# Transformer layer: feed-forward, mixer, cross-attention, feed-forward, final norm

A Trainium2 kernel in Tile, and a series of changes to it. Each change is traced through the code, then its result is given.

Weights stream from HBM in units of four 128 x 512 blocks into `raw` tiles, are split into a high and a low F32R part by ScalarE and VectorE, with a share of some low parts on GpSimd, and are multiplied on TensorE as three products per pair of parts. For chosen pairs of k-tiles `split_seven`, `Sums.make` and `seven` use a scheme of seven products in place of eight; other pairs go through plain units. `Stream` lists units and the operations that follow them, where `after` counts the units that must pass before an operation is placed. Tiles come from pools in which a tag has a fixed number of slots, and each phase opens its own scope pool, so dependencies between tiles and slot releases order the engines. `in_turn` and `among_weights` also keep the ScalarE and VectorE work on weights in the order of the code.

## The inputs

The reference program's inputs, by name, type and shape:

~~~text
x: float32 [1, 256, 2048]
mem: float32 [1, 256, 2048]
ffn1_norm: float32 [1, 2048]
ffn1_w_gate: float32 [1, 2048, 5632]
ffn1_w_up: float32 [1, 2048, 5632]
ffn1_w_down: float32 [1, 5632, 2048]
mix_norm: float32 [1, 2048]
w_in: float32 [1, 2048, 4112]
pool_w: float32 [1, 4, 256, 256]
pool_scale: float32 [1, 1024]
gla_w_a2: float32 [1, 16, 512]
gla_b_a: float32 [1, 512]
gla_head_norm: float32 [1, 1024]
w_out: float32 [1, 2048, 2048]
xattn_norm: float32 [1, 2048]
mem_norm: float32 [1, 2048]
xattn_w_q: float32 [1, 2048, 2048]
xattn_w_kv: float32 [1, 2048, 4096]
xattn_w_o: float32 [1, 2048, 2048]
ffn2_norm: float32 [1, 2048]
ffn2_w_gate: float32 [1, 2048, 5632]
ffn2_w_up: float32 [1, 2048, 5632]
ffn2_w_down: float32 [1, 5632, 2048]
final_norm: float32 [2048]
~~~

## The kernel

This version passes the check below. Parts that the changes do not touch are left out, as marked.

~~~python
from contextlib import ExitStack
import concourse.bass as bass
import concourse.tile as tile
from concourse import mybir
from concourse.masks import make_identity
F32 = mybir.dt.float32
F32R = mybir.dt.float32r
AF = mybir.ActivationFunctionType
ALU = mybir.AluOpType
AX = mybir.AxisListType
PSUM = bass.MemoryType.PSUM
P = 128
D = 2048
S = 256
M = 256
FF = 5632
KT = D // P
NB = 512
CH = 64
H = 4
DK = 128
DV = 256
EPS = 1e-6
XHD = D // H
WINDOWS = (2, 4, 8, 16)
PAD = 16
G_FFN1, G_MIX, G_X, G_MEM, G_FFN2, G_PS, G_HN, G_BA, G_END = 0, 16, 32, 48, 64, 80, 88, 96, 100
class Stream:
    AHEAD = 2
    RAW = 3
    FIRST = 4
    def __init__(self):
        self.items = []
        self.units = []
        self.pending = []
        self.behind = set()
    def _flush(self):
        due = [f for n, f in self.pending if n <= 0]
        self.pending = [(n, f) for n, f in self.pending if n > 0]
        self.items += [(None, f) for f in due]
    def op(self, f, after=0):
        self.pending.append((after, f))
        self._flush()
    def unit(self, load, f, split=None):
        self.items.append((len(self.units), f))
        self.units.append((load, split))
        self.pending = [(n - 1, h) for n, h in self.pending]
        self._flush()
    def clump_behind(self, at):
        return at + 1 < len(self.items) and getattr(self.items[at + 1][1], "clump", False)
# ... lines 51 to 76 left out
def build(ctx, tc, I, out):
    nc = tc.nc
    st = Stream()
    head = ctx.enter_context(tc.tile_pool(name="head", bufs=1))
    main = ctx.enter_context(tc.tile_pool(name="main", bufs=1))
    wpool = ctx.enter_context(tc.tile_pool(name="wpool", bufs=1))
    const = ctx.enter_context(tc.tile_pool(name="const", bufs=1))
    tmp = ctx.enter_context(tc.tile_pool(name="tmp", bufs=1))
    psum = ctx.enter_context(tc.tile_pool(name="psum", bufs=4, space=PSUM))
    scope = {"stack": None}
    def open_scope(name, shared=None):
        def f():
            scope["shared"] = shared or {}
            scope["stack"] = ExitStack()
            scope["pool"] = scope["stack"].enter_context(
                tc.tile_pool(name=name, bufs=1, reuse_waits="tile")
            )
        return f
    def shared_tile(tag, n, dt, name, bufs):
        homes = scope["shared"].get(tag)
        if homes:
            homes.append(homes.pop(0))
            tag, size, bufs = homes[-1]
        else:
            size = n
        return scope["pool"].tile([P, size], dt, tag=tag, name=name, bufs=bufs)[:, :n]
    def close_scope():
        scope["stack"].close()
        scope["stack"] = None
    def ptile(name):
        return psum.tile([P, 2, NB], F32, tag="ps", name=name)
    def four(ps):
        return ps.rearrange("p a (b c) -> p (a b) c", c=S)
    cnt = [0]
    def uid(s):
        cnt[0] += 1
        return f"{s}{cnt[0]}"
    def ctile():
        return scope["pool"].tile([P, 2, S], F32, tag="c", name=uid("c"), bufs=2)
    def ttile():
        return shared_tile("t", 2 * S, F32, uid("t"), 3).rearrange("p (a b) -> p a b", a=2)
    LINE = 32
    def whole_lines(pool, shape, dt, tag, name, bufs=1):
# ... lines 120 to 122 left out
        t = pool.tile([shape[0], -(-n // LINE) * LINE], dt, tag=tag, name=name, bufs=bufs)[:, :n]
# ... lines 124 to 128 left out
    def ctl(name, shape):
        return whole_lines(const, shape, F32, name, name)
    ident = head.tile([P, P], F32, tag="ident", name="ident")
    make_identity(nc, ident)
    ones = const.tile([P, P], F32, tag="ones", name="ones")
# ... lines 134 to 143 left out
    dram = ctx.enter_context(tc.tile_pool(name="dram", bufs=1, space=bass.MemoryType.DRAM))
    X = [dram.tile([S, 2 * NB], F32, tag=f"X{b}", name=f"X{b}") for b in range(2)]
    xs = main.tile([P, KT, 2, S], F32R, tag="xs", name="xs")
    ys = main.tile([P, KT, 2, S], F32R, tag="ys", name="ys")
    def gcol(i):
        return gains[:, i : i + 1]
    def bc(r, n=2):
        return r.unsqueeze(1).to_broadcast([P, n, r.shape[1]])
    def f32(ap):
        return ap.bitcast(F32)
    def spare_transposes(n):
        ps = ptile(uid("pwarm"))
        for _ in range(n):
            nc.tensor.transpose(ps[:, 0, :P], ident, ident)
    def rsqrt(dst, sums, n, w):
        v, r = chain[:, 0, :w], chain[:, 1, :w]
        nc.vector.tensor_scalar(
# ... lines 161 to 172 left out
    def diagonal(col):
        d = scope["pool"].tile([P, P], F32, tag="diag", name=uid("diag"), bufs=4)
        nc.vector.tensor_scalar_mul(d, ident, col)
        return d
    def spread(ps, t, d):
        nc.tensor.matmul(ps[:, t * P : (t + 1) * P], ones, d, start=True, stop=True)
    def split_scaled(dst, kt, src, scale):
        hi = nc.scalar.activation(dst[:, kt, 0, :], src, AF.Copy, scale=scale)
        return hi, low_scaled(dst, kt, src, scale)
    def low_scaled(dst, kt, src, scale):
        return nc.vector.scalar_tensor_tensor(
            out=dst[:, kt, 1, :], in0=src, scalar=scale, in1=f32(dst[:, kt, 0, :]),
            op0=ALU.mult, op1=ALU.subtract,
        )
    def split_four(dst, kt, v, gain):
        for j in range(4):
            hi = nc.scalar.activation(
                dst[:, kt + j, 0, :], v[:, j, :], AF.Copy, scale=gcol(gain + kt + j)
            )
        for j in range(4):
            lo = low_scaled(dst, kt + j, v[:, j, :], gcol(gain + kt + j))
        return hi, lo
    latest = {}
    def in_turn(engine, f):
        if engine in latest:
            with tc.issue_after(latest[engine].ins):
                latest[engine] = f()
        else:
            latest[engine] = f()
    def behind_weights(f):
        with tc.issue_after(latest["vector"].ins), tc.issue_after(latest["scalar"].ins):
            return f()
    def among_weights(f):
        scalar, vector = behind_weights(f)
        latest["vector"] = vector
        if scalar is not None:
            latest["scalar"] = scalar
    def split_weights(hi, lo, src):
        in_turn("scalar", lambda: nc.scalar.copy(hi, src))
        in_turn("vector", lambda: nc.vector.tensor_tensor(
            out=lo, in0=src, in1=f32(hi), op=ALU.subtract
        ))
    def split(hi, lo, src):
        high = nc.scalar.copy(hi, src)
        return high, nc.vector.tensor_tensor(out=lo, in0=src, in1=f32(hi), op=ALU.subtract)
    def split_pair(dst, kt, src):
        split(dst[:, kt : kt + 2, 0, :], dst[:, kt : kt + 2, 1, :], src)
    def row_squares(src, c):
        for h in range(2):
            j = tmp.tile([P, S], mybir.dt.bfloat16, tag="q", name=uid("q"))
            nc.scalar.activation(j, src[h], AF.Square, accum_out=ss[:, h, c : c + 1])
    diag, rows = {}, {}
    def finish_norm(n, spread_too=True):
        nc.vector.tensor_reduce(out=sums, in_=ss[:, :, :n], axis=AX.X, op=ALU.add)
        done = rsqrt(Rcol, sums, D, 2)
        if spread_too:
            diag["R"] = [diagonal(Rcol[:, t : t + 1]) for t in range(2)]
        return done
    def spread_norm():
# ... lines 232 to 234 left out
        R = rows["R"] = scope["pool"].tile([P, S], F32, tag="R", name=uid("R"))
        nc.vector.tensor_copy(R, ps[:, 0, :S])
    def joined(ps, dst, scale=None, first=False):
        c = ctile()
        nc.scalar.copy(c, ps[:, :, S:])
# ... lines 240 to 242 left out
        if scale is not None:
            nc.vector.tensor_tensor(out=dst, in0=dst, in1=bc(scale), op=ALU.mult)
    def block_a(srcs, act, evict, delays=(0, 1)):
        n_k = 4 * len(srcs)
        held = {}
        def unit(gi):
            def fn(wh, wl):
# ... lines 250 to 252 left out
                for kk in range(4):
# ... lines 254 to 256 left out
                    for n in range(4):
# ... lines 258 to 263 left out
                        for i, (o, w, x) in enumerate(parts):
                            nc.tensor.matmul(
                                o, w, x, start=k == 0 and i == 0, stop=last and i == 1
                            )
            return fn
        for gi, src in enumerate(srcs):
            st.unit(src, unit(gi))
        for p in range(2):
            st.op(lambda p=p: evict(p, held["ps"][p]), delays[p])
    def products(ps, act, k, h, wh, wl, first, last):
        tok = slice(h * P, (h + 1) * P)
        parts = [(act[:, k, 0, tok], wh), (act[:, k, 0, tok], wl), (act[:, k, 1, tok], wh)]
        for i, (a, w) in enumerate(parts):
            nc.tensor.matmul(ps, a, w, start=first and i == 0, stop=last and i == 2)
    def block_t(srcs, act, evict, delays=(0, 0), amid=None):
        n_k = 2 * len(srcs)
        held = {}
        def unit(gi):
            def fn(wh, wl):
                if gi == 0:
                    held["ps"] = [ptile(uid("pt")) for _ in range(2)]
                wh, wl = (w.rearrange("p (k j n) -> p k j n", j=2, n=NB) for w in (wh, wl))
                quarters = [(j, kk) for j in range(2) for kk in range(2)]
                if amid is not None and gi == 0:
                    quarters.sort(key=lambda q: q[1])
                for n, (j, kk) in enumerate(quarters):
                    if amid is not None and n == (1 if gi else 3):
                        amid(gi)
                    k = 2 * gi + kk
                    for h in range(2):
                        products(held["ps"][j][:, h, :], act, k, h, wh[:, kk, j], wl[:, kk, j],
                                 k == 0, k == n_k - 1)
            return fn
        for gi, src in enumerate(srcs):
            st.unit(src, unit(gi))
        for j in range(2):
            st.op(lambda j=j: evict(j, held["ps"][j]), delays[j])
    def jtile():
        return tmp.tile([P, NB], F32, tag="j", name=uid("j"))
    class Sums:
        def __init__(self, name, act, pairs, over, room):
            self.name, self.act, self.pairs, self.over = name, act, pairs, over
            self.room, self.where = room, {}
        def make(self, g):
            act, i = self.act, self.pairs.index(g)
            n = 3 if self.over else 4
            if i == 0 or i >= self.room:
                room, tag = (self.room, self.name) if i == 0 else (1, f"{self.name}{i}")
                t = scope["pool"].tile([P, room * 6 * P], F32R, tag=tag, name=uid(tag))
                held = min(len(self.pairs), self.room) if i == 0 else 1
                t = t[:, : held * 2 * n * P].rearrange("p (g a n s) -> p g a n s", a=2, n=n, s=P)
                self.where.update({i + k: t[:, k] for k in range(held)})
            own = self.where[i]
            a, k = jtile(), slice(2 * g, 2 * g + 2)
            nc.vector.tensor_tensor(
                out=a.rearrange("p (k s) -> p k s", k=2), in0=f32(act[:, k, 0, :]),
                in1=f32(act[:, k, 1, :]), op=ALU.add,
            )
            a = a.rearrange("p (n s) -> p n s", n=4)
            p11, p21, p12, p22 = (a[:, m] for m in range(4))
            nc.vector.tensor_tensor(out=p11, in0=p11, in1=p21, op=ALU.subtract)
            nc.vector.tensor_tensor(out=p21, in0=p22, in1=p21, op=ALU.subtract)
            nc.vector.scalar_tensor_tensor(
                out=p22, in0=p11, scalar=-1.0, in1=p22, op0=ALU.mult, op1=ALU.subtract
            )
            added = nc.vector.tensor_tensor(out=p12, in0=p12, in1=p22, op=ALU.add)
            split(own[:, 0], own[:, 1], a[:, 4 - n :])
            if self.over:
                split(act[:, 2 * g, 0, P:], act[:, 2 * g, 1, P:], p11)
            return None, added
        def parts(self, g):
            i, n = self.pairs.index(g), 3 if self.over else 4
            t = [[self.where[i][:, p, m] for p in range(2)] for m in range(n)]
            return [[self.act[:, 2 * g, p, P:] for p in range(2)]] + t if self.over else t
    SHARE = 768
    def low_parts(lo, src, hi, shared):
        n = lo.shape[1] - (SHARE if shared else 0)
        in_turn("vector", lambda: nc.vector.tensor_tensor(
            out=lo[:, :n], in0=src[:, :n], in1=f32(hi[:, :n]), op=ALU.subtract
        ))
        if shared:
            rest = nc.gpsimd.tensor_tensor(
                out=lo[:, n:], in0=src[:, n:], in1=f32(hi[:, n:]), op=ALU.subtract
            )
            tc.add_manual_dep(
                rest.ins, latest["vector"].ins.name,
                mybir.DependencyInfo(mybir.DependencyClass.Sync, mybir.DependencyReason.DATA),
                reason="between VectorE's sums",
            )
    def clump(f):
        f.clump = True
        return f
    def split_seven(u, raw, shared):
        w = raw.rearrange("p (b n) -> p b n", n=NB)
        th, tl = (
            wpool.tile([P, 4 * NB], F32R, tag=n, name=f"{n}{u}", bufs=st.AHEAD + 1)
            for n in ("wh", "wl")
        )
        rh, rl = (shared_tile(n, 3 * NB, F32R, f"{n}{u}", 2) for n in ("xh", "xl"))
        split_weights(rh, rl, raw[:, NB:])
        for o, a, b in (
            (w[:, 1::-1], w[:, 1:3], w[:, 0:1].to_broadcast([P, 2, NB])),
            (w[:, 2], w[:, 1], w[:, 2]),
            (w[:, 3], w[:, 2], w[:, 3]),
        ):
            in_turn("vector", lambda: nc.vector.tensor_tensor(out=o, in0=a, in1=b, op=ALU.add))
        for c in (slice(0, 2 * NB), slice(2 * NB, 4 * NB)):
            in_turn("scalar", lambda: nc.scalar.copy(th[:, c], raw[:, c]))
        for c in (slice(0, 2 * NB), slice(2 * NB, 4 * NB)):
            low_parts(tl[:, c], raw[:, c], th[:, c], shared and c.start)
        return [[x.rearrange("p (b n) -> p b n", n=NB) for x in (th, tl, rh, rl)]], None
    def seven(banks, act, sums, g, fresh, ends, weights, order):
        th, tl, rh, rl = weights
        k0, k1, lo, hi = 2 * g, 2 * g + 1, slice(0, P), slice(P, S)
        a11, a12, a22 = ([act[:, k, p, t] for p in range(2)] for k, t in ((k0, lo), (k1, lo), (k1, hi)))
        s3, n1, n4, s2 = sums.parts(g)
        table = {
            "P1": (a11, rh[:, 0], rl[:, 0]), "P3": (n4, rh[:, 1], rl[:, 1]),
            "P2": (a12, rh[:, 2], rl[:, 2]), "P5": (n1, th[:, 1], tl[:, 1]),
            "P7": (s3, th[:, 0], tl[:, 0]), "P6": (s2, th[:, 2], tl[:, 2]),
            "P4": (a22, th[:, 3], tl[:, 3]),
        }
        for n in order:
            (a, b), wh, wl = table[n]
            for j, (x, w) in enumerate(((a, wh), (a, wl), (b, wh))):
                nc.tensor.matmul(
                    banks[n], x, w, start=n in fresh and j == 0, stop=n in ends and j == 2
                )
    def parts_tile():
        return scope["pool"].tile([P, 4, NB], F32, tag="sg", name=uid("sg"), bufs=2)
    def block_s(srcs, act, sums, order, evict, merge=None, sevens=None, late=0, home=parts_tile,
                more=False):
        sevens = [g for g in order if g in (sevens or sums.pairs)]
        held, seen = {"banks": {}}, set()
        def banks(*names):
# ... lines 399 to 402 left out
        def open_whole():
            if "ps" not in held:
                c = banks("P2", "P4")
                held["ps"] = (banks("P3", "P0"), c)
        def open_parts():
            held["parts"] = (banks("P1", "P6"), banks("P7", "P5"))
        names = {(1, 0): "P2", (1, 1): "P4", (0, 0): "P3", (0, 1): "P0"}
        def unit_s(g):
            def fn(weights):
                if g == sevens[0]:
                    open_parts()
                open_whole()
                fresh = {f"P{i}" for i in range(1, 8)} - seen
                seen.update(fresh)
                ends = ("P1", "P5", "P6", "P7") if g == sevens[-1] else ()
                if "P1" in fresh:
                    order = ("P1", "P7", "P5", "P6", "P2", "P3", "P4")
                elif merge:
                    order = ("P1", "P2", "P4", "P3", "P5", "P6", "P7")
                else:
                    order = ("P1", "P2", "P3", "P7", "P5", "P6", "P4")
                seven(held["banks"], act, sums, g, fresh, ends, weights, order)
            return fn
        def unit_p(g):
# ... lines 427 to 466 left out
        for j in (1, 0):
            f = lambda j=j: join(j)
            st.op(f if merge else clump(f))
    def block_b(srcs, act, evict, delay=0):
        n_k = 4 * len(srcs)
        held = {}
# ... lines 473 to 486 left out
    def wload(dst, w, k0, n, n0, cols=NB):
        nc.sync.dma_start(
            dst, w[k0 * P : (k0 + n) * P, n0 : n0 + cols].rearrange("(k p) n -> p k n", p=P)
        )
    def wblock(w, n0, k0=0, nk=KT):
        def src(k):
            return lambda raw: wload(raw.rearrange("p (k n) -> p k n", n=NB), w, k, 4, n0)
        return [src(k0 + k) for k in range(0, nk, 4)]
    loaded = []
    def wwide(w, n0, k0=0, nk=KT):
        def src(k):
            def load(raw):
                raw = raw.rearrange("p (k n) -> p k n", n=2 * NB)
                if len(loaded) < 3:
                    for kk in range(2):
                        parts = (0, NB) if not loaded else (0,)
                        for c in parts:
                            n = 2 * NB // len(parts)
                            wload(raw[:, kk : kk + 1, c : c + n], w, k + kk, 1, n0 + c, n)
                else:
                    wload(raw, w, k, 2, n0, 2 * NB)
                next(first_loads, None)
                loaded.append(1)
            return load
        return [src(k0 + k) for k in range(0, nk, 2)]
    def wtwo(wa, wb, n0, k0=0, nk=KT):
        def src(k):
            def load(raw):
                raw = raw.rearrange("p (k j n) -> p k j n", j=2, n=NB)
                for j, w in enumerate((wa, wb)):
                    wload(raw[:, :, j, :], w, k, 2, n0)
            return load
        return [src(k0 + k) for k in range(0, nk, 2)]
    def gain_columns(names, queue):
        t = rows["gain"] = scope["pool"].tile([P, P], F32, tag="gain", name=uid("gain"), bufs=2)
# ... lines 522 to 533 left out
    def x_tile(b):
        xrows[b] = scope["pool"].tile([P, 2, 2 * NB], F32, tag="sg", name=uid("x"), bufs=2)
        return xrows[b]
# ... lines 537 to 545 left out
    def first_load_order():
        for c in range(1, 8):
            load_x(c)
            yield
    first_loads = first_load_order()
    def x_cols(c, n):
        b = c // (2 * NB)
        return xrows[b][:, :, c - b * 2 * NB : c - b * 2 * NB + n]
# ... lines 554 to 565 left out
    def amid_first(u):
        for c in ((1,), (2,), (3, 4))[u] if u < 3 else (u + 2,):
            if c < 8:
                x_chunk(c)
    def x_squares(c):
        with tc.issue_after(rows["parts", c, 1][0].ins):
            row_squares([x_cols(c * S, S)[:, h] for h in range(2)], c)
# ... lines 573 to 585 left out
    def store_x(b):
        for h in range(2):
            nc.sync.dma_start(X[b][h * P : (h + 1) * P, :], xrows[b][:, h])
    def residual(scale, b, last=1):
        def evict(j, ps):
            x = x_cols((2 * b + j) * NB, NB)
            nc.vector.scalar_tensor_tensor(
                out=x, in0=ps, scalar=scale, in1=x, op0=ALU.mult, op1=ALU.add
            )
            if j == last:
                store_x(b)
        return evict
    def early_parts(scale, b):
        def merge(minus, plus):
            for j, e, s in ((1, plus, scale), (0, minus, -scale)):
                x = x_cols((2 * b + j) * NB, NB)
                nc.vector.scalar_tensor_tensor(
# ... lines 603 to 613 left out
    def fold(c, gain):
        v = four(ptile(uid("px")))
        x = x_cols(c * NB, NB)
        for j in range(4):
            for h in range(2):
                nc.tensor.transpose(
                    v[:, j, h * P : (h + 1) * P], x[:, h, j * P : (j + 1) * P], ident
                )
        def parts():
            return split_four(xs, 4 * c, v, gain)
        among_weights(parts) if c >= 2 else parts()
        for h in range(2):
            q = tmp.tile([P, NB], F32, tag="j", name=uid("j"))
            nc.scalar.activation(q, x[:, h], AF.Square, accum_out=ss[:, h, c : c + 1])
    class IntoX:
        def __init__(self, pairs, after, orders, sevens, over=True):
            self.sums = Sums("ye", ys, pairs, over, 2)
            self.after, self.orders, self.sevens = after, orders, sevens
        def make_sums(self, after=None):
            for g, n in zip(self.sums.pairs, after or self.after):
                st.op(lambda g=g: among_weights(lambda: self.sums.make(g)), n)
    WHOLE = IntoX((0, 4), (2, 5), ((1, 2, 3, 5, 0, 6, 4, 7), (1, 2, 0, 3, 4, 5, 6, 7)),
                  ((0, 4), (0, 4)))
    OUTPUT = IntoX((0, 4), (0, 4), ((1, 2, 3, 5, 0, 6, 4, 7), (1, 2, 0, 3, 4, 5, 6, 7)),
                   ((0, 4), (0, 4)))
    REST = IntoX((0,), (2,), ((1, 2, 3, 4, 0, 5), None), ((0,), ()), False)
    END = IntoX((0,), None, None, None)
    def into_x(w, act, scale, gain=None, k0=0, nk=KT, spread_too=True, src=None, way=OUTPUT):
        for b in range(2):
            st.op(lambda b=b: fetch_x(b, src), 2)
            cols = wwide(w, b * 2 * NB, k0, nk)
            if way.sevens[b]:
                block_s(cols, act, way.sums, way.orders[b], residual(scale, b, 0),
                        early_parts(scale, b), way.sevens[b])
            else:
                block_t(cols, act, residual(scale, b))
            if gain is not None:
                for j in range(2):
                    st.op(lambda c=2 * b + j: fold(c, gain), 1)
        if gain is not None:
            st.op(lambda: finish_norm(4, spread_too), 2)
            if spread_too:
                st.op(spread_norm, 3)
    FF_PARTS = ((0, 4), (4, 4), (8, 3))
    PAIRS, ORDER = (0, 2, 4, 6), (0, 1, 2, 3, 4, 6, 5, 7)
    CLEAR = 7
    def ffn(wg, wu, wd, down, amid=None, end=None):
        gate = {}
        x_sums = Sums("xe", xs, PAIRS, True, 4)
        def hidden():
            e = scope["pool"].tile([P, 4, NB], F32, tag="sg", name=uid("sg"), bufs=2)
            return {0: e[:, 2:4], 1: e[:, 0:2]}
        def ev_gate(j, c, fresh):
            if fresh and fresh == 1 + j:
                gate["new"] = hidden()
            g = gate["new"][j] if fresh else c
            gate[j] = g
            for h in range(2):
                nc.scalar.activation(g[:, h, :], c[:, h, :], AF.Silu, scale=Rcol[:, h : h + 1])
        def late_up(held, j, c):
            behind_weights(lambda: ev_up(j, c, held))
        def ev_up(j, c, held=gate):
            g = held[j]
            for h in range(2):
                nc.vector.scalar_tensor_tensor(
                    out=g[:, h, :], in0=c[:, h, :], scalar=Rcol[:, h : h + 1], in1=g[:, h, :],
                    op0=ALU.mult, op1=ALU.mult,
                )
        def turn(g, k, queued=False):
            v = rows_turned(g)
            parts = lambda: split(ys[:, k : k + 4, 0, :], ys[:, k : k + 4, 1, :], v)
            among_weights(parts) if queued else parts()
        for i, g in enumerate(PAIRS):
            st.op(lambda g=g: among_weights(lambda: x_sums.make(g)), (2, 4, 6, 8)[i])
        for lo, n in FF_PARTS:
            whole = n == KT // 4
            for b in range(0, n - 1, 2):
                n0 = (lo + b) * NB
                if lo == b == 0:
                    block_t(wwide(wg, n0), xs, lambda j, ps: ev_gate(j, ps, 1), amid=amid)
                else:
                    block_s(wwide(wg, n0), xs, x_sums, ORDER, lambda j, c: ev_gate(j, c, 0))
                held, up = {}, {}
                into_down = whole and b
                if into_down:
                    st.behind.add(len(st.units) - 1)
# ... lines 700 to 726 left out
    def first_factor():
        nc.scalar.activation(chain[:, 1, 0:2], invc[:, 0:2], AF.Sqrt)
        done = finish_norm(8, False)
        return nc.scalar.activation(sums, Rcol, AF.Silu), done
    st.op(lambda: among_weights(first_factor), 6)
    st.op(more_gains, 14)
    st.op(lambda: turn_gains(G_MIX, G_END), 35)
    def down_first(wd, k0, nk, last, way):
        way.make_sums()
        into_x(wd, ys, 0.5, G_MIX if last else None, k0, nk, src=None if k0 else I["x"][0],
               way=way)
# ... lines 738 to 743 left out
    def mt(name, shape, tag=None, bufs=1):
        t = whole_lines(scope["pool"], shape, F32, tag or name, uid(name), bufs)
        mix[name] = t
        return t
# ... lines 748 to 756 left out
    def m4():
        return scope["pool"].tile([P, 2 * 2 * (S + PAD)], F32, tag="m4", name=uid("m4"), bufs=3)
    def as_pad(t):
        return t[:, : 2 * (S + PAD)].rearrange("p (a b) -> p a b", a=2)
    def as_four(t):
        return t[:, : 4 * S].rearrange("p (a b) -> p a b", a=4)
    def ev_pool(b):
        def evict(p, ps):
            g = 2 * b + p
            w = WINDOWS[g]
            u, s0, s1 = (as_pad(m4()) for _ in range(3))
            L = S + PAD
            nc.gpsimd.memset(u[:, :, :PAD], 0.0)
            joined(ps, u[:, :, PAD:], rows["R"])
            src, dst, other, n = u, s0, s1, 1
            while n < w:
                lo = 2 * n - 1
                nc.vector.tensor_tensor(
                    out=dst[:, :, lo:L], in0=src[:, :, lo:L], in1=src[:, :, lo - n : L - n], op=ALU.add
                )
                src, dst, other, n = dst, other, dst, 2 * n
            nc.vector.scalar_tensor_tensor(
                out=src[:, :, PAD : PAD + w - 1], in0=src[:, :, PAD : PAD + w - 1], scalar=float(w),
                in1=bc(invc[:, : w - 1]), op0=ALU.mult, op1=ALU.mult,
            )
            nc.vector.scalar_tensor_tensor(
                out=src[:, :, PAD:], in0=src[:, :, PAD:], scalar=1.0 / w, in1=u[:, :, PAD:],
                op0=ALU.mult, op1=ALU.subtract,
            )
            split_pair(ys, 8 + 2 * g, src[:, :, PAD:])
        return evict
    def load_pool(raw):
        nc.sync.dma_start(
            raw.rearrange("p (g t d) -> p g t d", g=4, t=2),
            I["pool_w"][0].rearrange("g (t p) d -> p g t d", p=P),
        )
# ... lines 793 to 806 left out
    def pool_out(g):
        for dt in range(2):
            split_scaled(ys, 2 * g + dt, mix["pp", g][:, dt, :], gcol(G_PS + 2 * g + dt))
    def load_a(raw):
        nc.sync.dma_start(
            raw[:, : KT * 16].rearrange("p (k c) -> p k c", c=16),
            w_in[:, 8 * NB :].rearrange("(k p) c -> p k c", p=P),
        )
    def split_a(w, raw):
        src = raw[:, : KT * 16].rearrange("p (k c) -> p k c", c=16)
        v = w.rearrange("p (k c) -> p k c", c=P)
# ... lines 818 to 834 left out
    def decay():
# ... lines 836 to 855 left out
        E = mt("E", [P, 4 * 4])
# ... lines 857 to 866 left out
        F = mt("F", [P, 3, 4])
# ... lines 868 to 895 left out
        def evict(ps):
            if b == 0:
                mt("v", [P, 2, 2 * NB])
                s = mt("ST", [P, 2, S])
                nc.gpsimd.memset(s[64:128, 0, 0:CH], 0.0)
                nc.gpsimd.memset(s[64:128, 1, 2 * CH : 3 * CH], 0.0)
            for h in range(2):
                nc.scalar.activation(
                    mix["v"][:, h, b * NB : (b + 1) * NB], ps[:, h, :], AF.Copy, scale=Rcol[:, h : h + 1]
                )
        return evict
    def scores(h):
# ... lines 908 to 910 left out
        QD = m4()
# ... lines 912 to 948 left out
    def head_squares(h):
        sq = mix["osq", h]
        nc.vector.tensor_tensor(out=sq[:, 0, :], in0=sq[:, 0, :], in1=sq[:, 1, :], op=ALU.add)
    def head_norms(b):
        pn = ptile(uid("pn"))
        for i in range(2):
            sq = mix["osq", 2 * b + i]
            for t in range(2):
                nc.tensor.matmul(
                    pn[:, 0, 2 * i + t : 2 * i + t + 1], sq[:, 0, t * P : (t + 1) * P],
                    ones[:, 0:1], start=True, stop=True,
                )
        r = mt("r", [P, 4])
# ... lines 962 to 970 left out
    def ev_g(b):
        def evict(p, ps):
            h = 2 * b + p
            t = ttile()
            joined(ps, t, rows["R"], b == 0)
            nc.scalar.activation(t, t, AF.Silu)
            for vt in range(2):
                nc.vector.scalar_tensor_tensor(
                    out=t[:, vt, :], in0=mix["oz", b][:, 2 * p + vt, :], scalar=gcol(G_HN + 2 * h + vt),
                    in1=t[:, vt, :], op0=ALU.mult, op1=ALU.mult,
                )
            split_pair(ys, 8 + 2 * h, t)
        return evict
    for b in range(2):
        block_b(wblock(w_in, (4 + b) * NB), xs, ev_v(b))
        for i in range(2):
            h = 2 * b + i
# ... lines 988 to 991 left out
        st.op(lambda b=b: head_norms(b), 5 - 2 * b)
        st.op(lambda b=b: head_scale(b), 6 - b)
    block_a(wblock(w_in, 6 * NB), xs, ev_g(0), (0, 0))
    block_a(wblock(w_in, 7 * NB), xs, ev_g(1))
    st.op(close_scope, 1)
    OUT_HOMES = {"T": [("kv", D, 2)], "xh": [("kv", D, 2), ("att", 3 * NB, 2)],
                 "xl": [("att", 3 * NB, 2), ("PT", D, 1)]}
    Q_HOMES = {"T": [("sg", D, 2)], "xh": [("att", 3 * NB, 2)],
               "xl": [("PT", D, 1), ("att", 3 * NB, 2)]}
    KV_HOMES = {"T": [("sg", D, 2)], "xh": [("att", 3 * NB, 2)], "xl": [("att", 3 * NB, 2)]}
    def homes(of):
        return lambda: scope.update(shared={tag: list(of[tag]) for tag in of})
    st.op(open_scope("s_x"), 1)
    st.op(homes(OUT_HOMES), 1)
    xa = {}
    def xt(name, shape, dt=F32, tag=None, bufs=1):
        t = whole_lines(scope["pool"], shape, dt, tag or name, uid(name), bufs)
        xa[name] = t
        return t
    def mem_in():
        for h in range(2):
            t = xt(f"mem{h}", [P, D], tag="kv", bufs=2)
            nc.sync.dma_start(t, I["mem"][0, h * P : (h + 1) * P, :])
    def mem_squares(lo, hi):
        for c in range(lo, hi):
            row_squares([xa[f"mem{h}"][:, c * S : (c + 1) * S] for h in range(2)], c)
    def mem_norm():
        nc.vector.tensor_reduce(out=sums, in_=ss, axis=AX.X, op=ALU.add)
        rsqrt(Rm, sums, D, 2)
        for h in range(2):
            nc.vector.tensor_scalar_mul(xa[f"mem{h}"], xa[f"mem{h}"], Rm[:, h : h + 1])
    def mem_fold(c):
        v = four(ptile(uid("tm")))
        for j in range(4):
            for h in range(2):
                nc.tensor.transpose(
                    v[:, j, h * P : (h + 1) * P],
                    xa[f"mem{h}"][:, c * NB + j * P : c * NB + (j + 1) * P], ident,
                )
        split_four(xs, 4 * c, v, G_MEM)
    OUTPUT.make_sums((1, 4))
    into_x(I["w_out"][0], ys, 1.0, G_X, spread_too=False)
    st.op(homes(Q_HOMES))
    st.op(mem_in, 2)
    for c in range(4):
        st.op(lambda c=c: behind_weights(lambda: mem_squares(2 * c, 2 * c + 2)), c + 3)
    st.op(lambda: behind_weights(mem_norm), 7)
    w_q, w_kv, w_o = I["xattn_w_q"][0], I["xattn_w_kv"][0], I["xattn_w_o"][0]
    q_sums, Q_ORDER = Sums("ye", xs, (4, 5), True, 2), ((0, 1, 2, 3, 6, 4, 5, 7),
                                                        (0, 1, 4, 2, 5, 3, 6, 7))
    Q_SEVENS = ((4,), (4, 5))
    kv_sums, KV_ORDER = Sums("ye", xs, (0, 4), True, 2), (1, 5, 2, 0, 3, 6, 4, 7)
    held = {}
    def ev_Q(b):
        def evict(j, c):
            for h in range(2):
                nc.scalar.activation(c[:, h, :], c[:, h, :], AF.Copy, scale=Rcol[:, h : h + 1])
            held["Q", b, j] = c
        return evict
    def turn_Q(b, j):
        k = 8 * b + 4 * j
        split(ys[:, k : k + 4, 0, :], ys[:, k : k + 4, 1, :], rows_turned(held["Q", b, j]))
    def turn_K(h):
        v = rows_turned(held["K", h])
        K = xa["K", h] = xt("K", [P, 4, 2, M], F32R, tag="kv", bufs=2)
        split(K[:, :, 0, :], K[:, :, 1, :], v)
    def ev_V(b):
        def evict(j, c):
            V = xa["V", 2 * b + j] = xt("V", [P, 2, 2, XHD], F32R, tag="kv", bufs=2)
            split(V[:, :, 0, :], V[:, :, 1, :], c)
        return evict
    def logits(h):
        ps = ptile(uid("pl"))
        for t in range(2):
            tok = slice(t * P, (t + 1) * P)
            parts = [(d, a, b) for d in range(4) for a, b in ((0, 0), (0, 1), (1, 0))]
            for i, (d, a, b) in enumerate(parts):
                nc.tensor.matmul(
                    ps[:, t, :M], ys[:, 4 * h + d, a, tok], xa["K", h][:, d, b, :],
                    start=i == 0, stop=i == 11,
                )
        scale = XHD ** -0.5
        nm, sm = xt("nm", [P, 2], bufs=2), xt("sm", [P, 2], bufs=2)
        nc.vector.tensor_reduce(out=nm, in_=ps[:, :, :M], axis=AX.X, op=ALU.max)
        nc.vector.tensor_scalar_mul(nm, nm, -scale)
        pr = xa["P", h] = xt("P", [P, 2, M], bufs=2)
        for t in range(2):
            nc.scalar.activation(
                pr[:, t, :], ps[:, t, :M], AF.Exp, scale=scale, bias=nm[:, t : t + 1],
                accum_out=sm[:, t : t + 1],
            )
        nc.vector.reciprocal(out=sm, in_=sm)
        for t in range(2):
            nc.vector.tensor_scalar_mul(pr[:, t, :], pr[:, t, :], sm[:, t : t + 1])
    def probs(h):
        ps = ptile(uid("pt"))
        for mtile in range(2):
            for t in range(2):
                nc.tensor.transpose(
                    ps[:, mtile, t * P : (t + 1) * P], xa["P", h][:, t, mtile * P : (mtile + 1) * P], ident
                )
        if h % 2 == 0:
            xt("PT", [P, D], F32R)
        PT = xa["PT", h] = xa["PT"][:, h % 2 * 4 * S : (h % 2 + 1) * 4 * S].rearrange(
            "p (m a s) -> p m a s", m=2, a=2
        )
        split(PT[:, :, 0, :], PT[:, :, 1, :], ps[:, :, :S])
    def values(h):
        for p in range(2):
            ps = ptile(uid("pv"))
            for d in range(2):
                col = slice((2 * p + d) * P, (2 * p + d + 1) * P)
                parts = [(m, a, b) for m in range(2) for a, b in ((0, 0), (0, 1), (1, 0))]
                for i, (m, a, b) in enumerate(parts):
                    nc.tensor.matmul(
                        ps[:, d, :S], xa["V", h][:, m, a, col], xa["PT", h][:, m, b, :],
                        start=i == 0, stop=i == 5,
                    )
            split_pair(ys, 4 * h + 2 * p, ps[:, :, :S])
    for g, after in zip(q_sums.pairs, (3, 7)):
        st.op(lambda g=g: among_weights(lambda: q_sums.make(g)), after)
    for b in range(2):
        block_s(wwide(w_q, b * 2 * NB), xs, q_sums, Q_ORDER[b], ev_Q(b), sevens=Q_SEVENS[b])
        for j in (1, 0):
            st.op(lambda b=b, j=j: turn_Q(b, j), 1)
        if b == 0:
            for c, after in enumerate((5, 7, 6, 9)):
                st.op(lambda c=c: mem_fold(c), after)
    st.op(homes(KV_HOMES))
    for g, after in zip(kv_sums.pairs, (0, 2)):
        st.op(lambda g=g: among_weights(lambda: kv_sums.make(g)), after)
    for b in range(2):
        block_s(wwide(w_kv, b * 2 * NB), xs, kv_sums, KV_ORDER, lambda j, c, b=b: held.__setitem__(
            ("K", 2 * b + j), c))
        for j in (1, 0):
            h = 2 * b + j
            st.op(lambda h=h: turn_K(h), 1)
        for h in (2 * b, 2 * b + 1):
            st.op(lambda h=h: logits(h), 2)
            st.op(lambda h=h: probs(h), 3)
        block_s(wwide(w_kv, D + b * 2 * NB), xs, kv_sums, KV_ORDER, ev_V(b))
        for h in (2 * b, 2 * b + 1):
            st.op(lambda h=h: values(h), 1)
    st.op(homes(OUT_HOMES))
    OUTPUT.make_sums()
    into_x(w_o, ys, 1.0, G_FFN2, spread_too=False)
    st.op(close_scope, 1)
    st.op(open_scope("s_ffn2"), 1)
    fin = {}
    def last_gain():
        t = scope["pool"].tile([P, 4 * 6 * P], F32, tag="xe", name="gB")
        fin["gB"] = t[:, :D]
        nc.sync.dma_start(fin["gB"], I["final_norm"].partition_broadcast(P))
    def down_last(wd, k0, nk, last, way):
        if last:
            down_end(wd, k0, nk, way)
        else:
            way.make_sums()
            into_x(wd, ys, 0.5, None, k0, nk, way=way)
    def end_parts(b):
        def home():
            n = (4 * 6 * P, 4 * NB)[b]
            t = scope["pool"].tile([P, n], F32, tag=("xe", "T")[b], name=uid("eb"))
            return t[:, : 4 * NB].rearrange("p (a n) -> p a n", a=4)
        return home
    END_ORDER = ((1, 2, 3, 0, 4), (1, 2, 0, 3, 4))
    def down_end(wd, k0, nk, way):
        acc_ps, kept = {}, []
        def mm(b, k, h, wh, wl):
            wh, wl = (w.rearrange("p (k j n) -> p k j n", j=2, n=NB) for w in (wh, wl))
            for j in range(2):
                nb = 2 * b + j
                if b == 0 and h == 0:
                    acc_ps[nb] = ptile(uid("pe"))
                for kk in range(2):
                    products(acc_ps[nb][:, h, :], ys, k + kk, h, wh[:, kk, j], wl[:, kk, j],
                             b == 0 and kk == 0, kk == 1)
                if h == 0:
                    update(nb, h)
# ... lines 1171 to 1173 left out
            def fn(wh, wl):
                kept.append((wh, wl))
                mm(b, nk - 2, 0, wh, wl)
            return fn
        def update(nb, h):
            if h == 0:
                t = scope["pool"].tile([P, 3 * NB], F32, tag=("xh", "xl")[nb % 2], name=uid("O"), bufs=2)
                fin[nb] = t[:, : 2 * NB].rearrange("p (h n) -> p h n", h=2)
            xn = x_cols(nb * NB, NB)[:, h]
            return nc.vector.scalar_tensor_tensor(
                out=xn, in0=acc_ps[nb][:, h, :], scalar=0.5, in1=xn, op0=ALU.mult, op1=ALU.add
            )
        def square(nb, h):
            return nc.scalar.activation(
                fin[nb][:, h], x_cols(nb * NB, NB)[:, h], AF.Square, accum_out=ss[:, h, nb : nb + 1]
            )
# ... lines 1190 to 1194 left out
        def in_order(ins):
            return tc.keep_in_program_order(ins)
# ... lines 1197 to 1225 left out
        def store(h, at, n, queue):
            return queue.dma_start(
                out[0, h * P : (h + 1) * P, at : at + n], x_cols(at, n)[:, h]
            )
# ... lines 1230 to 1255 left out
        def ready_sqrt():
            tc.keep_in_program_order(nc.scalar.activation(sums, Rcol, AF.Sqrt))
# ... lines 1258 to 1272 left out
    def load(u):
        raws[u] = wpool.tile([P, 4 * NB], F32, tag="raw", name=f"raw{u}", bufs=st.RAW)
        st.units[u][0](raws[u])
    def split_unit(u, own, shared):
# ... lines 1277 to 1279 left out
        parts = [
            wpool.tile([P, 4 * NB], F32R, tag=t, name=f"{t}{u}", bufs=st.AHEAD + 1)
# ... lines 1282 to 1304 left out
_INS = ['x', 'mem', 'ffn1_norm', 'ffn1_w_gate', 'ffn1_w_up', 'ffn1_w_down', 'mix_norm', 'w_in',
# ... lines 1306 to 1308 left out
_OUT = (1, S, D)
def program(shapes):
    import concourse.bacc as _bacc
    nc = _bacc.Bacc("TRN2", target_bir_lowering=False, num_devices=1)
    args = {
        name: nc.dram_tensor(f"in_{name}", shapes[name], F32, kind="ExternalInput").ap()
        for name in _INS
    }
    out = nc.dram_tensor("out", _OUT, F32, kind="ExternalOutput").ap()
# ... lines 1318 to 1328 left out
~~~

## The check

Each version is built for the chip and then run in the instruction-level simulator with its race detector on. The run must end, and the outputs must be finite and agree with the reference within bounds. A version can fail by a data race (a PSUM bank conflict among them), a semaphore race, a deadlock, NaN or inf, wrong values, a read of memory that it has not written, or a refusal by the build. The simulator fills memory that was never written with NaN and refuses most reads of bytes that still belong to an earlier tile. Tile gives a tile its slot at its first write; tiles of one tag take their slots in the order in which the code first writes them, while other ready work may be reordered; a deadlock over slots is found when the kernel is built.

## Change 1, to the kernel above

~~~diff
--- before.py
+++ after.py
@@ -354,23 +354,24 @@
         f.clump = True
         return f
     def split_seven(u, raw, shared):
+        t = shared_tile("T", 4 * NB, F32, f"T{u}", 1)
         w = raw.rearrange("p (b n) -> p b n", n=NB)
+        v = t.rearrange("p (b n) -> p b n", n=NB)
         th, tl = (
             wpool.tile([P, 4 * NB], F32R, tag=n, name=f"{n}{u}", bufs=st.AHEAD + 1)
             for n in ("wh", "wl")
         )
         rh, rl = (shared_tile(n, 3 * NB, F32R, f"{n}{u}", 2) for n in ("xh", "xl"))
-        split_weights(rh, rl, raw[:, NB:])
         for o, a, b in (
-            (w[:, 1::-1], w[:, 1:3], w[:, 0:1].to_broadcast([P, 2, NB])),
-            (w[:, 2], w[:, 1], w[:, 2]),
-            (w[:, 3], w[:, 2], w[:, 3]),
+            (v[:, 0:2], w[:, 1:3], w[:, 0:1].to_broadcast([P, 2, NB])),
+            (v[:, 2], v[:, 0], w[:, 2]),
+            (v[:, 3], v[:, 2], w[:, 3]),
         ):
             in_turn("vector", lambda: nc.vector.tensor_tensor(out=o, in0=a, in1=b, op=ALU.add))
+        split_weights(rh, rl, raw[:, NB:])
         for c in (slice(0, 2 * NB), slice(2 * NB, 4 * NB)):
-            in_turn("scalar", lambda: nc.scalar.copy(th[:, c], raw[:, c]))
-        for c in (slice(0, 2 * NB), slice(2 * NB, 4 * NB)):
-            low_parts(tl[:, c], raw[:, c], th[:, c], shared and c.start)
+            in_turn("scalar", lambda: nc.scalar.copy(th[:, c], t[:, c]))
+        low_parts(tl, t, th, shared)
         return [[x.rearrange("p (b n) -> p b n", n=NB) for x in (th, tl, rh, rl)]], None
     def seven(banks, act, sums, g, fresh, ends, weights, order):
         th, tl, rh, rl = weights
@@ -379,8 +380,8 @@
         s3, n1, n4, s2 = sums.parts(g)
         table = {
             "P1": (a11, rh[:, 0], rl[:, 0]), "P3": (n4, rh[:, 1], rl[:, 1]),
-            "P2": (a12, rh[:, 2], rl[:, 2]), "P5": (n1, th[:, 1], tl[:, 1]),
-            "P7": (s3, th[:, 0], tl[:, 0]), "P6": (s2, th[:, 2], tl[:, 2]),
+            "P2": (a12, rh[:, 2], rl[:, 2]), "P5": (n1, th[:, 0], tl[:, 0]),
+            "P7": (s3, th[:, 1], tl[:, 1]), "P6": (s2, th[:, 2], tl[:, 2]),
             "P4": (a22, th[:, 3], tl[:, 3]),
         }
         for n in order:
~~~

The change writes split_seven's weight sums to a separate "T" tile instead of in place in raw, splits raw afterwards, and reorders the table and low_parts call to match. Two things are to be checked: whether each T tile's first write, in its own tag or in kv or sg, can get a slot without a circular wait, and whether th and tl blocks match P5 and P7.

Three adds write t; besides the second and third add, the two `nc.scalar.copy(th[:, c], t[:, c])` and low_parts are its only readers. The copies and low_parts need wh and wl slots, three each, which earlier units' matmuls free. With no homes, T has one slot, and each T waits for the previous seven's low_parts.

Under OUT_HOMES T is in kv and xh alternates between kv and att, so four sevens first write T1, xh1, T2, T3, xh3, T4. While T3 holds one of two slots, xh3 needs one that T2 or xh1 held; low_parts and matmuls of earlier units release both. In sg, the x rows end with fold one unit into w_q, whose first seven is its sixth unit. A Q or K block's parts are turned one unit into the next block, a V block's are split by ev_V right after its last unit, and T holds no sg slot while waiting for another. In kv, mem is fetched after w_out's last seven, and values reads V one unit into w_o, whose first seven is its fifth unit. All waits point backward.

raw is no longer overwritten, so rh and rl split w1, w2, w3. v[:, 0] is w0+w1 and v[:, 1] is w0+w2. P5 takes block 0 for n1 = a22-a21, P7 block 1 for s3 = a11-a21; P1+P4+P6+P7 then gives a21·w1 + a22·w3.

Verdict: it passes the check.

Result: the version passed the check.

## Change 2, on top of change 1

~~~diff
--- before.py
+++ after.py
@@ -627,16 +627,16 @@
             q = tmp.tile([P, NB], F32, tag="j", name=uid("j"))
             nc.scalar.activation(q, x[:, h], AF.Square, accum_out=ss[:, h, c : c + 1])
     class IntoX:
-        def __init__(self, pairs, after, orders, sevens, over=True):
-            self.sums = Sums("ye", ys, pairs, over, 2)
+        def __init__(self, pairs, after, orders, sevens, over=True, room=2, folds=(1, 1, 1, 1)):
+            self.sums, self.folds = Sums("ye", ys, pairs, over, room), folds
             self.after, self.orders, self.sevens = after, orders, sevens
         def make_sums(self, after=None):
             for g, n in zip(self.sums.pairs, after or self.after):
                 st.op(lambda g=g: among_weights(lambda: self.sums.make(g)), n)
     WHOLE = IntoX((0, 4), (2, 5), ((1, 2, 3, 5, 0, 6, 4, 7), (1, 2, 0, 3, 4, 5, 6, 7)),
                   ((0, 4), (0, 4)))
-    OUTPUT = IntoX((0, 4), (0, 4), ((1, 2, 3, 5, 0, 6, 4, 7), (1, 2, 0, 3, 4, 5, 6, 7)),
-                   ((0, 4), (0, 4)))
+    OUTPUT = IntoX((0, 4, 6), (0, 4, 9), ((1, 2, 3, 5, 0, 6, 4, 7), (1, 2, 0, 3, 4, 5, 6, 7)),
+                   ((0, 4), (0, 4, 6)), room=3, folds=(1, 1, 2, 2))
     REST = IntoX((0,), (2,), ((1, 2, 3, 4, 0, 5), None), ((0,), ()), False)
     END = IntoX((0,), None, None, None)
     def into_x(w, act, scale, gain=None, k0=0, nk=KT, spread_too=True, src=None, way=OUTPUT):
@@ -650,9 +650,9 @@
                 block_t(cols, act, residual(scale, b))
             if gain is not None:
                 for j in range(2):
-                    st.op(lambda c=2 * b + j: fold(c, gain), 1)
+                    st.op(lambda c=2 * b + j: fold(c, gain), way.folds[2 * b + j])
         if gain is not None:
-            st.op(lambda: finish_norm(4, spread_too), 2)
+            st.op(lambda: finish_norm(4, spread_too), way.folds[3] + 1)
             if spread_too:
                 st.op(spread_norm, 3)
     FF_PARTS = ((0, 4), (4, 4), (8, 3))
@@ -1030,7 +1030,7 @@
                     xa[f"mem{h}"][:, c * NB + j * P : c * NB + (j + 1) * P], ident,
                 )
         split_four(xs, 4 * c, v, G_MEM)
-    OUTPUT.make_sums((1, 4))
+    OUTPUT.make_sums((1, 4, 9))
     into_x(I["w_out"][0], ys, 1.0, G_X, spread_too=False)
     st.op(homes(Q_HOMES))
     st.op(mem_in, 2)
~~~

The change gives OUTPUT a third pair, 6, used only in its second block, with room for three sums, and delays the last two folds and finish_norm by one unit. Two things are to be checked: whether make(6) rewrites ys only after the first block's plain read of pair 6, and whether the later folds still find their x rows intact around close_scope.

With `over` true, make(6) writes `act[:, 2 * g, 0, P:]`, the second token half of ys k-tile 12. The first block's order (1, 2, 3, 5, 0, 6, 4, 7) reads pair 6 plainly as its sixth unit. Delay 9 places make(6) after nine units: the whole first block and pair 1 of the second. The second block reaches pair 6 as its seventh unit, with its sums made. room=3 gives a tile of 3·6·128 columns, and three sums of 2·3·128 fill it.

After w_o, close_scope and open_scope have delay 1 and fold(2) and fold(3) delay 2, so both read x rows of a closed pool. A tile is released only after all its accessors, so with `reuse_waits="tile"` a tile of the new pool waits until the folds have read the bytes it takes over. x_sums.make(0) also has delay 2 but is queued later, so both folds take the one j slot before its jtile, and its xe tile waits only for earlier work.

After w_out no scope closes. finish_norm, delay 3, is queued ahead of mem_squares(0, 2) with delay 3, so it reads ss columns 0 to 3 first.

Verdict: it passes the check.

Result: the version passed the check.

## Change 3, on top of change 2

~~~diff
--- before.py
+++ after.py
@@ -999,7 +999,8 @@
                  "xl": [("att", 3 * NB, 2), ("PT", D, 1)]}
     Q_HOMES = {"T": [("sg", D, 2)], "xh": [("att", 3 * NB, 2)],
                "xl": [("PT", D, 1), ("att", 3 * NB, 2)]}
-    KV_HOMES = {"T": [("sg", D, 2)], "xh": [("att", 3 * NB, 2)], "xl": [("att", 3 * NB, 2)]}
+    KV_TURNS = [("att", 3 * NB, 2)] * 2 + [("att", 3 * NB, 2), ("kv", D, 2), ("att", 3 * NB, 2)] * 3
+    KV_HOMES = {"T": [("sg", D, 2)], "xh": KV_TURNS, "xl": KV_TURNS}
     def homes(of):
         return lambda: scope.update(shared={tag: list(of[tag]) for tag in of})
     st.op(open_scope("s_x"), 1)
@@ -1041,12 +1042,13 @@
     q_sums, Q_ORDER = Sums("ye", xs, (4, 5), True, 2), ((0, 1, 2, 3, 6, 4, 5, 7),
                                                         (0, 1, 4, 2, 5, 3, 6, 7))
     Q_SEVENS = ((4,), (4, 5))
-    kv_sums, KV_ORDER = Sums("ye", xs, (0, 4), True, 2), (1, 5, 2, 0, 3, 6, 4, 7)
+    kv_sums = Sums("ye", xs, (0, 4, 2), True, 3)
+    KEY_ORDER, KV_ORDER = (1, 5, 2, 0, 3, 6, 4, 7), (1, 5, 3, 0, 6, 4, 2, 7)
     held = {}
     def ev_Q(b):
         def evict(j, c):
             for h in range(2):
-                nc.scalar.activation(c[:, h, :], c[:, h, :], AF.Copy, scale=Rcol[:, h : h + 1])
+                nc.scalar.activation(c[:, h, :], c[:, h, :], AF.Copy, scale=xa["Rq"][:, h : h + 1])
             held["Q", b, j] = c
         return evict
     def turn_Q(b, j):
@@ -1071,14 +1073,12 @@
                     ps[:, t, :M], ys[:, 4 * h + d, a, tok], xa["K", h][:, d, b, :],
                     start=i == 0, stop=i == 11,
                 )
-        scale = XHD ** -0.5
         nm, sm = xt("nm", [P, 2], bufs=2), xt("sm", [P, 2], bufs=2)
-        nc.vector.tensor_reduce(out=nm, in_=ps[:, :, :M], axis=AX.X, op=ALU.max)
-        nc.vector.tensor_scalar_mul(nm, nm, -scale)
+        nc.vector.tensor_reduce(out=nm, in_=ps[:, :, :M], axis=AX.X, op=ALU.max, negate=True)
         pr = xa["P", h] = xt("P", [P, 2, M], bufs=2)
         for t in range(2):
             nc.scalar.activation(
-                pr[:, t, :], ps[:, t, :M], AF.Exp, scale=scale, bias=nm[:, t : t + 1],
+                pr[:, t, :], ps[:, t, :M], AF.Exp, bias=nm[:, t : t + 1],
                 accum_out=sm[:, t : t + 1],
             )
         nc.vector.reciprocal(out=sm, in_=sm)
@@ -1109,6 +1109,10 @@
                         start=i == 0, stop=i == 5,
                     )
             split_pair(ys, 4 * h + 2 * p, ps[:, :, :S])
+    def query_factor():
+        xt("Rq", [P, 2])
+        nc.vector.tensor_scalar_mul(xa["Rq"], Rcol, XHD ** -0.5)
+    st.op(query_factor, 3)
     for g, after in zip(q_sums.pairs, (3, 7)):
         st.op(lambda g=g: among_weights(lambda: q_sums.make(g)), after)
     for b in range(2):
@@ -1119,17 +1123,18 @@
             for c, after in enumerate((5, 7, 6, 9)):
                 st.op(lambda c=c: mem_fold(c), after)
     st.op(homes(KV_HOMES))
-    for g, after in zip(kv_sums.pairs, (0, 2)):
+    for g, after in zip(kv_sums.pairs, (0, 2, 5)):
         st.op(lambda g=g: among_weights(lambda: kv_sums.make(g)), after)
     for b in range(2):
-        block_s(wwide(w_kv, b * 2 * NB), xs, kv_sums, KV_ORDER, lambda j, c, b=b: held.__setitem__(
-            ("K", 2 * b + j), c))
+        block_s(wwide(w_kv, b * 2 * NB), xs, kv_sums, KV_ORDER if b else KEY_ORDER,
+                lambda j, c, b=b: held.__setitem__(("K", 2 * b + j), c),
+                sevens=() if b else (0, 4))
         for j in (1, 0):
             h = 2 * b + j
             st.op(lambda h=h: turn_K(h), 1)
         for h in (2 * b, 2 * b + 1):
-            st.op(lambda h=h: logits(h), 2)
-            st.op(lambda h=h: probs(h), 3)
+            st.op(lambda h=h: logits(h), 1)
+            st.op(lambda h=h: probs(h), 2)
         block_s(wwide(w_kv, D + b * 2 * NB), xs, kv_sums, KV_ORDER, ev_V(b))
         for h in (2 * b, 2 * b + 1):
             st.op(lambda h=h: values(h), 1)
~~~

The change adds pair 2 to kv_sums, puts some xh and xl tiles in kv slots, moves the logit scale into Rq, and runs logits and probs one unit earlier. Two things are to be checked: whether xh and xl tiles in kv get slots without a circular wait with K and V, and whether make(2) rewrites xs only after the first key block's plain read.

KV_TURNS has 2 + 9 = 11 entries, and the four blocks hold 2 + 3 + 3 + 3 sevens. The first key block stays in att; in each later block the middle seven, pair 4 as sixth unit, puts xh and xl in the two kv slots. turn_K and logits now both have delay 1, so both K tiles are written and last read after the V block's first unit. wh and wl, three slots each, keep splitting two units ahead, so the sixth unit's tiles follow K. Its matmuls free them before ev_V writes V after the eighth unit, and values reads V after the next block's first unit. Each kv pair waits only for work before it.

make(2), delay 5, rewrites the second token half of xs k-tile 4. KEY_ORDER reads pair 2 plainly as its third unit. Later blocks have `sevens=()` or none, which falls back to sums.pairs, so they never read pair 2 plainly.

query_factor follows finish_norm at the same delay 3 and puts Rcol times XHD ** -0.5 into Rq. Logits arrive scaled, `negate=True` yields minus their maximum, and Exp takes that as bias.

Verdict: it passes the check.

Result: the version passed the check.
